# A change to a kernel

A Trainium2 kernel in raw Bass. Each change is traced through the code before it is run; then its result is given, and at the end why.

## The inputs

From the reference program:

~~~python
D_MODEL = 1024
BATCH = 1
SEQ = 1024
DEPTH = 2
CTX_LEN = 256
GRID_W = 64
MIX_W = D_MODEL
FOURIER_W = MIX_W // 4
FOURIER_GROUPS = 4
FOURIER_GD = FOURIER_W // FOURIER_GROUPS
POOL_W = MIX_W // 4
POOL_WINDOWS = (2, 4, 8, 16)
POOL_GD = POOL_W // len(POOL_WINDOWS)
ATTN_W = MIX_W - FOURIER_W - POOL_W
QK_DIM = 64
V_DIM = 2 * QK_DIM
N_HEADS = ATTN_W // V_DIM
QK_W = N_HEADS * 2 * QK_DIM
Q_BLOCK = 128
ROPE_THETA = 10000.0
EPS = 1e-6
A_OFF = 0
B_OFF = A_OFF + FOURIER_W
Q_OFF = B_OFF + POOL_W
K_OFF = Q_OFF + QK_W
V_OFF = K_OFF + QK_W
G_OFF = V_OFF + ATTN_W
IN_W = G_OFF + MIX_W
DEPTH_2 = 1
CHUNK = 64
SUB = 16
N_SUB = CHUNK // SUB
A_HEADS = 8
A_DK = 128
A_KEY = A_HEADS * A_DK
A_DV = D_MODEL // A_HEADS
B_HEADS = 4
B_KEY = D_MODEL // 2
B_DK = B_KEY // B_HEADS
B_DV = D_MODEL // B_HEADS
B_RANK = 16
B_GATE_NORM = 16.0
C_HEADS = 8
C_DK = 128
C_KEY = C_HEADS * C_DK
C_DV = D_MODEL // C_HEADS
C_CONV = 4
C_QKV = 2 * C_KEY + D_MODEL
D_FF = 4 * D_MODEL
def setup_inputs(seed=0):
    out = dict(first_inputs(seed))
    for name, value in second_inputs(seed + 1).items():
        if name != "x":
            out[name + "_2"] = value
    return out
def setup_inputs(seed=0):
    import zlib
    import numpy as np
    out = dict(_drawn_inputs(seed))
    spreads = {}
    factors = {'qk_norm_g': 8.0, 'lam_vecs': 2.81, 'subln_g': 3.789}
    for name, (base, spread) in spreads.items():
        noise = np.random.default_rng([zlib.crc32(name.encode()), seed]).standard_normal(out[name].shape)
        drawn = base * np.exp(spread * noise) if base else spread * noise
        out[name] = jnp.asarray(drawn.astype(out[name].dtype))
    for name, factor in factors.items():
        out[name] = (out[name] * factor).astype(out[name].dtype)
    return out
~~~

## The kernel

This version passes the check below. Parts that the changes do not touch are left out, as marked.

~~~python
from contextlib import ExitStack, contextmanager
import math
import concourse.bass as bass
import concourse.mybir as mybir
F32 = mybir.dt.float32
F32R = mybir.dt.float32r
ALU = mybir.AluOpType
ACT = mybir.ActivationFunctionType
AX = mybir.AxisListType
P = 128
D = 1024
KD = D // P
SEQ, CTX = 1024, 256
NT, NTC = SEQ // P, CTX // P
NTA = NT + NTC
DEPTH = 2
EPS = 1e-6
CH = 512
FW = 256
HEADS, QK, DV = 4, 64, 128
# ... lines 21 to 26 left out
NCK = SEQ // CK
# ... lines 28 to 41 left out
    before = nc.snapshot_sems()
# ... lines 43 to 45 left out
def modulations(C):
    nc, ins = C.nc, C.ins
    NCH = 3 * D // CH
# ... lines 49 to 56 stand in the diff
        w = sb("w", [P, NB, KD, CH])
        bm = sb("bm", [2, DEPTH, 3 * D])
        mrow = sb("mrow", [2, DEPTH, 3 * D])
        ng = sb("ng", [P, DEPTH, KD])
        lv = sb("lv", [P, DEPTH, 4, QK])
        lp = sb("lp", [P, DEPTH, 2, QK])
        ls = sb("ls", [P, DEPTH, 4])
        cr = sb("cr", [4 * 24, P])
        ps = st.enter_context(nc.psum_tensor("m_ps", [P, NB, CH], F32))
        psT = st.enter_context(nc.psum_tensor("m_psT", [P, DEPTH, 16, 2], F32))
        psC = st.enter_context(nc.psum_tensor("m_psC", [P, 4 * 24], F32))
# ... lines 68 to 83 left out
        block = st.enter_context(nc.Block())
        chunk = lambda n: (n // NCH, slice(n % NCH * CH, (n % NCH + 1) * CH))
        @block.sync
        def _(sp):
# ... lines 88 to 100 left out
            for l in range(DEPTH):
                for r in range(2):
                    sp.dma_start(bm[r:r + 1, l, :], ins["b_mod"][l:l + 1, :]).then_inc(s_b, 16)
            with nc.allow_non_contiguous_dma("4 KB of channel vectors each"):
                for l in range(DEPTH):
                    sp.dma_start(ng[:, l, :], ins["norm_g"][l].rearrange("(k p) -> p k", p=P)).then_inc(s_b, 16)
# ... lines 107 to 112 stand in the diff
            sp.dma_start(cr[:], ins["gdn_conv_2"][0].rearrange("j (s p) -> (j s) p", p=P)).then_inc(s_cr, 16)
            for n in range(NB, NCH + NB):
# ... lines 115 to 125 left out
            sp.wait_ge(s_gd, 16 * DEPTH)
# ... lines 127 to 142 left out
        def _(pe):
# ... lines 144 to 151 left out
            for m in range(0, N, 2):
# ... lines 153 to 156 left out
                for k in range(KD):
                    for n in (m, m + 1):
                        half = slice(HALF * (n % 2), HALF * (n % 2 + 1))
# ... lines 160 to 167 left out
        def _(dve):
# ... lines 169 to 177 left out
            def lam_sums():
                dve.wait_ge(s_lv, 16 * DEPTH)
# ... lines 180 to 184 left out
            def lams():
                dve.wait_ge(s_le, 1)
                for l in range(DEPTH):
                    dve.tensor_tensor(C.neglams[l][:], ls[:, l, 3:4], ls[:, l, 2:3], ALU.subtract)
                dve.drain()
                for l in range(DEPTH):
                    lam_init = 0.8 - 0.6 * math.exp(-0.3 * l)
                    dve.tensor_scalar(C.neglams[l][:], C.neglams[l][:], lam_init, None, ALU.subtract)
            dve.wait_ge(s_b, 16 * 3 * DEPTH)
# ... lines 194 to 203 left out
def norm_project(C, tag, x_in, norms, segs, gains=(), next_loads=None):
    nc, ins = C.nc, C.ins
    NB = 8
    SG = 4
    KH = KD // 2
    with ExitStack() as st:
        sb = lambda n, s, dt=F32: st.enter_context(nc.sbuf_tensor(f"{tag}_{n}", s, dt))
        sem = lambda n: nc.alloc_semaphore(f"{tag}_{n}")
        raw = sb("raw", [P, 2, KH, CH])
        wh = sb("wh", [P, 2, KH, CH], F32R)
# ... lines 214 to 221 stand in the diff
        full = sb("full", [P, 2, KD, P])
        ps = st.enter_context(nc.psum_tensor(f"{tag}_ps", [P, NB, CH], F32))
# ... lines 224 to 232 left out
        s_xl = [sem(f"x_loaded{b}") for b in range(XB)]
# ... lines 234 to 244 left out
        block = st.enter_context(nc.Block())
        normed = [(t, r) for t0, m, r in norms for t in range(t0, t0 + m)]
        NN = len(normed)
        part = lambda ap, half, t: ap[:, half * KH:(half + 1) * KH, t * P:(t + 1) * P]
        plan, n0, c0 = [], 0, 0
        for s in segs:
            chunks = s["w"].shape[1] // CH
            per = len(s["tiles"]) if s["kind"] == "token" else 2 * (CH // P)
# ... lines 253 to 263 left out
        def _(pe):
            def product(s, kh, j, u):
                for k in range(KH):
                    kk = kh * KH + k
                    for q, (first, second) in enumerate(((0, 0), (0, 1), (1, 0))):
                        h, w = (C.hi, C.lo)[first], (wh, wl)[second]
                        if s["kind"] == "token":
                            t = s["tiles"][j]
                            lhsT, rhs = h[:, kk, t * P:(t + 1) * P], w[:, kh, k, :]
                        else:
                            cc, half = j // 2, j % 2
# ... lines 275 to 327 left out
        def split_and_take(eng, split, take, units, boundary):
            for q, s in enumerate(plan):
                boundary(q, s)
                def step(i, b, more):
                    c = s["c0"] + s["group"] * i + b
                    if more:
                        eng.wait_ge(s_half, c + 1)
                        split(0, c + 1)
                    for j in units(s):
                        take(s, i, b * s["per"] + j)
                    if more:
                        eng.wait_ge(s_mm, s["n0"] + s["per"] * (s["group"] * i + b + 1))
                        split(1, c + 1)
# ... lines 341 to 353 left out
        def _(act):
            act.sem_inc(s_eA, NB // 2)
            def split(kh, c):
                act.wait_ge(s_raw[kh], 16 * (c + 1))
                act.copy(wh[:, kh], raw[:, kh]).then_inc(s_wh[kh], 1)
# ... lines 359 to 361 left out
            def boundary(q, s):
# ... lines 363 to 369 stand in the diff
                t, r = normed[i]
# ... lines 371 to 378 left out
                act.copy(part(C.hi, 0, t), full[:, i % 2, 0:KH]).then_inc(s_hA, 1)
# ... lines 380 to 389 stand in the diff
        @block.gpsimd
        def _(pool):
# ... lines 392 to 394 left out
            def rest(i):
                t = normed[i][0]
# ... lines 397 to 418 left out
        def _(dve):
            dve.sem_inc(s_eD, NB // 2)
            def split(kh, c):
                dve.wait_ge(s_wh[kh], c + 1)
                dve.tensor_tensor(wl[:, kh], raw[:, kh], wh[:, kh], ALU.subtract).then_inc(s_wl[kh], 1)
# ... lines 424 to 426 left out
            def scaled(i):
# ... lines 428 to 430 left out
                dve.tensor_scalar(xs[:, i % 2, :], xt[:, i % XB, :], rs[:, i:i + 1], None, ALU.mult).then_inc(s_xs, 1)
            def shape(i):
                t, r = normed[i]
# ... lines 434 to 445 left out
            for i in range(NN):
                shape(i)
                if i == 0:
                    for kh in range(2):
                        split(kh, 0)
# ... lines 451 to 455 left out
            split_and_take(dve, split, take, lambda s: () if s["act"] else range(1, s["per"], 2), boundary)
        @block.sync
        def _(sp):
# ... lines 459 to 461 left out
                sp.dma_start(raw[:, kh], s["wv"][:, kh * KH:(kh + 1) * KH, ds(chunk * CH, CH)]).then_inc(s_raw[kh], 16)
# ... lines 463 to 469 stand in the diff
                load(plan[0], kh, 0)
# ... lines 471 to 479 left out
            def step(s, i, b, target, chunk):
# ... lines 481 to 484 left out
                for j in range(s["per"]):
# ... lines 486 to 491 left out
                    if s["kind"] == "token":
                        t = s["tiles"][j]
                        dst = s["out"][t * P:(t + 1) * P, ds((s["group"] * i + b) * CH, CH)]
                    else:
                        cc, half = j // 2, j % 2
                        dst = s["out"][ds((s["group"] * i + b) * CH + cc * P, P), half * CH:(half + 1) * CH]
# ... lines 498 to 522 left out
def seven_products(C, x_in, first, groups, gains):
    nc, ins = C.nc, C.ins
    NB, SG, XB = 8, 4, 4
    KH = KD // 2
    NOPS, UN = 7, 14
    PAD, JOBS = 16, 3 * C_HEADS
    XS = (0, 4, 1, 3, 6, 5, 2)
    NQ = len(groups)
    NU = UN * NQ
    with ExitStack() as st:
        sb = lambda n, s, dt=F32, k=st: k.enter_context(nc.sbuf_tensor(f"p2_{n}", s, dt))
        sem = lambda n: nc.alloc_semaphore(f"p2_{n}")
        raw = C.spare[:].rearrange("p (b k n) -> p b k n", b=4, k=KH)
        R11, R12, R21, R22 = (raw[:, b] for b in range(4))
# ... lines 537 to 548 stand in the diff
        ms = sb("ms", [P, NT])
        rs = sb("rs", [P, NT])
        with ExitStack() as early:
            narrow = sb("narrow", [P, KD, 2 * RANK], F32, early)
            narrow_hi = sb("narrow_hi", [P, KD, 2 * RANK], F32R, early)
            narrow_lo = sb("narrow_lo", [P, KD, 2 * RANK], F32R, early)
        rows = sb("rows", [P, PAD + SEQ])
# ... lines 556 to 562 stand in the diff
        pt = ps[:, NB - 2:NB, :].rearrange("p b (k n) -> p (b k) n", n=P)
        s_raw = [sem(f"plain{h}_loaded") for h in range(2)]
# ... lines 565 to 571 left out
        s_xl = [sem(f"x_loaded{b}") for b in range(XB)]
# ... lines 573 to 639 left out
        z = rows[:, PAD:]
        job_at = {UN * q + p: n for n, (q, p) in enumerate(spots)}
        weight = lambda n, tap: C.cw[:, tap, n // C_HEADS, n % C_HEADS:n % C_HEADS + 1]
        taken = lambda tap: rows[:, PAD - 3 + tap:PAD - 3 + tap + SEQ]
# ... lines 644 to 650 left out
        def _(sp):
            pv = first["w"].rearrange("(k p) n -> p k n", p=P)
            def load(kh, c):
                sp.dma_start(plain[kh], pv[:, kh * KH:(kh + 1) * KH, c * CH:(c + 1) * CH]).then_inc(s_raw[kh], 16)
# ... lines 655 to 661 stand in the diff
            def store_plain(c, u):
                sp.wait_ge(s_eA if u % 2 == 0 else s_eD, 4 * c + u // 2 + 1)
# ... lines 664 to 683 left out
            with nc.allow_non_contiguous_dma("64-byte rows, 128 KB in all"):
# ... lines 685 to 700 left out
            def load_rows(n):
# ... lines 702 to 710 left out
                sp.dma_start(rows[:, PAD:], r[n % C_HEADS * P:(n % C_HEADS + 1) * P, :]).then_inc(s_rl, 16)
# ... lines 712 to 773 left out
        def _(pe):
# ... lines 775 to 863 left out
            for q in range(NQ):
                token = groups[q]["kind"] == "token"
                for i in range(NOPS):
# ... lines 867 to 870 left out
                    for u in range(2):
                        g = UN * q + 2 * i + u
                        pe.wait_ge(s_lo, g + 1)
                        for j in range(4):
# ... lines 875 to 877 left out
                            for k in range(2):
                                kk = 2 * u + k
                                for e, (a, b) in enumerate(((xh, th), (xh, tl), (xl, th))):
# ... lines 881 to 894 left out
        def _(act):
            def split(kh, c):
                act.wait_ge(s_raw[kh], 16 * (c + 1))
                act.copy(wh[kh][:], plain[kh]).then_inc(s_wh[kh], 1)
            def take(c, u):
                n = NB * c + u
                act.wait_ge(s_mm, n + 1)
                if n >= SG:
# ... lines 903 to 909 stand in the diff
                act.wait_ge(s_T, i + 1)
# ... lines 911 to 916 left out
                act.copy(part(xh, 0, i), full[:, i % 2, 0:KH]).then_inc(s_hA, 1)
            def sum_hi(n, b, src):
                act.wait_ge(s_sum, n)
                act.copy(xh[b][:], src).then_inc(s_sh, 1)
            def unit_hi(g):
# ... lines 922 to 930 left out
                act.copy(th[:, g % 2], (R11, T, R21, R12, R22, R11, R21)[i][:, 2 * u:2 * u + 2]).then_inc(s_hi, 1)
            def partial(q, j):
# ... lines 933 to 935 left out
                act.copy(U1[:, j, :], ps[:, 4 * (q % 2) + j, :]).then_inc(s_U, 1)
# ... lines 937 to 969 left out
                act.activation(cv[:], cv[:], ACT.Silu).then_inc(s_cs, 1)
# ... lines 971 to 980 stand in the diff
            split(0, 1)
# ... lines 982 to 984 left out
            split(1, 1)
# ... lines 986 to 990 left out
            sum_hi(1, 5, T[:])
            act.wait_ge(s_half, 2)
            sum_hi(3, 4, U2[:])
# ... lines 994 to 996 left out
            sum_hi(3, 3, U1[:])
# ... lines 998 to 1000 left out
            sum_hi(4, 6, T[:])
# ... lines 1002 to 1027 left out
        def _(pool):
# ... lines 1029 to 1031 left out
            def rest(i):
                pool.wait_ge(s_hA, i + 1)
                pool.tensor_tensor(part(xl, 0, i), full[:, i % 2, 0:KH], part(xh, 0, i), ALU.subtract).then_inc(s_lA, 1)
# ... lines 1035 to 1045 left out
            pool.memset(rows[:, 0:PAD], 0.0).then_inc(s_pad, 1)
# ... lines 1047 to 1060 left out
        def _(dve):
            def split(kh, c):
                dve.wait_ge(s_wh[kh], c + 1)
                dve.tensor_tensor(wl[kh][:], plain[kh], wh[kh][:], ALU.subtract).then_inc(s_wl[kh], 1)
# ... lines 1065 to 1070 left out
            def scaled(i):
# ... lines 1072 to 1074 left out
                dve.tensor_scalar(xs(i), xt(i), rs[:, i:i + 1], None, ALU.mult).then_inc(s_xs, 1)
            def shape(i):
# ... lines 1077 to 1083 left out
                dve.tensor_tensor(part(xl, 1, i), full[:, i % 2, KH:], part(xh, 1, i), ALU.subtract).then_inc(s_lD, 1)
# ... lines 1085 to 1092 left out
            def sum_lo(n, b, src):
                dve.wait_ge(s_sh, n)
                dve.tensor_tensor(xl[b][:], src, xh[b][:], ALU.subtract).then_inc(s_sl, 1)
            def unit_lo(g):
# ... lines 1097 to 1100 left out
                dve.tensor_tensor(tl[:, g % 2], (R11, T, R21, R12, R22, R11, R21)[i][:, 2 * u:2 * u + 2], th[:, g % 2], ALU.subtract).then_inc(s_lo, 1)
            def T1(q):
                for b in range(2):
                    dve.wait_ge(s_R[b], 16 * (q + 1))
                dve.tensor_tensor(R12, R12, R11, ALU.subtract).then_inc(s_T1, 1)
            def T2(q):
                dve.wait_ge(s_R[3], 16 * (q + 1))
                dve.drain()
                dve.tensor_tensor(T[:], R22, R12, ALU.subtract).then_inc(s_T2, 1)
            def T3(q):
                dve.drain()
                dve.tensor_tensor(R11, T[:], R11, ALU.subtract).then_inc(s_T3, 1)
            def T4(q):
                dve.drain()
                dve.tensor_tensor(R21, R21, T[:], ALU.subtract).then_inc(s_T4, 1)
            def joined(q, i, j):
# ... lines 1117 to 1126 left out
                dve.tensor_tensor(to, (U2 if i in (3, 6) else U1)[:, j, :], product, ALU.add).then_inc(s_C, 1)
                if i == 5:
                    dve.tensor_tensor(U2[:, j, :], U2[:, j, :], product, ALU.add).then_inc(s_C, 1)
# ... lines 1130 to 1144 left out
            for i in range(NT):
                shape(i)
                if i == 0:
                    for kh in range(2):
                        split(kh, 0)
                if i + 2 < NT:
                    scaled(i + 2)
            split(0, 1)
            for u in range(1, NB, 2):
                take(0, u)
            split(1, 1)
# ... lines 1156 to 1162 left out
            chain(T[:], (xh[0][:], None), (xh[6][:], sub), (xl[0][:], add), (xl[6][:], sub)).then_inc(s_sum, 1)
            sum_lo(1, 5, T[:])
            chain(U1[:], (xh[6][:], None), (xh[2][:], add), (xl[6][:], add), (xl[2][:], add)).then_inc(s_sum, 1)
            chain(U2[:], (U1[:], None), (xh[0][:], sub), (xl[0][:], sub)).then_inc(s_sum, 1)
            sum_lo(2, 4, U2[:])
            T1(0)
            chain(T[:], (xh[1][:], None), (U2[:], sub), (xl[1][:], add)).then_inc(s_sum, 1)
            for u in range(1, NB, 2):
                take(1, u)
            sum_lo(3, 3, U1[:])
            sum_lo(4, 6, T[:])
            T2(0)
            for g in range(NU):
                q, i, u = g // UN, g % UN // 2, g % 2
                if g % UN == 2:
# ... lines 1178 to 1188 stand in the diff
                        joined(q, i, j)
                if g == 4:
# ... lines 1191 to 1198 left out
def prepare_space(C, l):
    nc, ins = C.nc, C.ins
    tiles = NT if l == DEPTH - 1 else NTA
    NR = 3
# ... lines 1203 to 1205 left out
    own = [("flip", [P, P]), ("G1n", [P, 2, P]), ("ytx", [P, 2, 2, CH + 8]), ("rev", [P, 2, FW]), ("dftc", [P, 2, NTC, CTX]),
           ("band", [P, 5, 4, P]), ("wfb", [P, 2, P]), ("wpb", [P, 2, P]), ("psc", [P, 2, P]), ("G", [P, 2, 2, P]),
           ("ytc", [P, 2, 2, CTX]), ("sq", [P, 2, 2 * 512]), ("ss", [P, 2, 16]), ("rs", [P, 2, 16]), ("nrm", [P, 2, 2 * 512]),
           ("t1", [P, 2 * 512]), ("mixf", [P, tiles, 2 * FW]), ("dft1", [P, NT, CH])]
    early = [("ab", [P, tiles, 2 * FW]), ("dft0", [P, NT, CH]), ("raw", [P, NR, 2 * 512]), ("nyq", [P, 8]), ("chan", [P, 2, P]),
             ("gq", [P, 2, QK]), ("cg", [P, 2, NT, QK]), ("sg", [P, 2, NT, QK])]
    kept = 4 * (2 * HEADS * (SEQ + CTX))
    busy = 4 * (2 * KD * (SEQ + CTX) + 3 * KD * CH + 4 * CH)
    with ExitStack() as st:
        sb = lambda n, s: st.enter_context(nc.sbuf_tensor(f"f{l}_{n}", s, F32))
# ... lines 1216 to 1218 left out
        F.tensors += [sb(n, s) for n, s in early]
    ab, dft0, raw, nyq, chan, gq, cg, sg = F.tensors[len(own):]
    sem = lambda n: nc.alloc_semaphore(f"f{l}_{n}")
# ... lines 1222 to 1249 left out
def prepare(C, l, F):
    nc, ins = C.nc, C.ins
    last = l == DEPTH - 1
    tiles = NT if last else NTA
    NR = F.NR
    with ExitStack() as st:
        sem = lambda n: nc.alloc_semaphore(f"f{l}_{n}")
# ... lines 1257 to 1260 left out
        py = lambda d: ps[:, d % 2, :]
# ... lines 1262 to 1265 left out
        pr = lambda t: ps[:, t % 2, 0:FW]
# ... lines 1267 to 1285 left out
        s_o = sem("branch_out")
# ... lines 1287 to 1292 left out
        HALF = NT // 2
# ... lines 1294 to 1299 left out
        def _(sp):
# ... lines 1301 to 1322 left out
            sp.wait_ge(s_st, 16 * tiles)
        @block.tensor
        def _(pe):
# ... lines 1326 to 1371 left out
            def turned_rows(t):
# ... lines 1373 to 1379 left out
                from_columns(pr(t), lambda g, c: ytx[:, g, c, k:k + P], negated).then_inc(s_r, 1)
            def branch_out(t):
                n = at[t]
                if n < 2:
                    pe.wait_ge(s_pc, tiles)
# ... lines 1385 to 1396 left out
                mm.then_inc(s_o, 1)
# ... lines 1398 to 1440 left out
        def _(act):
            def squares(n):
# ... lines 1443 to 1446 left out
                act.activation(sq[:, n % 2, a:z], raw[:, n % NR, a:z], ACT.Square).then_inc(s_sq, 1)
# ... lines 1448 to 1458 left out
            def take_context_dft(d):
                g, c = d // 2, d % 2
                act.wait_ge(s_y, UX + d + 1)
                act.copy(ytc[:, g, c, :], py(d)[:, 0:CTX]).then_inc(s_yc, 1)
# ... lines 1463 to 1465 left out
            def take_turned(t):
                act.wait_ge(s_r, turned.index(t) + 1)
                if t >= 6:
                    act.wait_ge(s_o, at[t - 2] + 1)
                act.copy(rev[:, t % 2, :], pr(t)).then_inc(s_rc, 1)
            def take_out(t):
                act.wait_ge(s_o, at[t] + 1)
# ... lines 1473 to 1530 left out
        def _(dve):
# ... lines 1532 to 1547 left out
            def normed(n):
# ... lines 1549 to 1580 left out
            for n in range(NTA):
                normed(n)
                if n + 2 < NTA:
                    sums(n + 2)
def attention_out(C, l, x_in, x_out):
    nc, ins = C.nc, C.ins
    SCALE = QK ** -0.5
# ... lines 1588 to 1593 stand in the diff
        wh = sb("wh", [P, KD, D], F32R)
        wl = sb("wl", [P, KD, D], F32R)
        yTh = sb("yTh", [P, 2, KD, P], F32R)
        yTl = sb("yTl", [P, 2, KD, P], F32R)
        pr = sb("pr", [P, 2, 2, SEQ + CTX])
# ... lines 1599 to 1613 left out
        sq = up
        xt = sb("xt", [P, 2, D])
        gate = sb("gate", [P, D])
        ps = st.enter_context(nc.psum_tensor(f"a{l}_ps", [P, 8, CH], F32))
        scx = lambda m: ps[:, 2 * m:2 * m + 2, :].rearrange("p a b -> p (a b)")
        scc = lambda m: ps[:, 4, m * CTX:(m + 1) * CTX]
# ... lines 1620 to 1639 left out
        s_o = sem("pv_done")
# ... lines 1641 to 1654 left out
        for n in range(HEADS * (tiles + 2)):
# ... lines 1656 to 1659 left out
            if n < U:
# ... lines 1661 to 1665 left out
        def _(sp):
# ... lines 1667 to 1673 left out
            def load_x(t):
                if t >= 2:
                    sp.wait_ge(s_xs[t % 2], 16 * (t // 2))
                sp.dma_start(xt[:, t % 2, :], x_in(t)).then_inc(s_x[t % 2], 16)
            def store_x(t):
                sp.wait_ge(s_xu, t + 1)
                sp.dma_start(x_out(t), xt[:, t % 2, :]).then_inc(s_xs[t % 2], 16)
# ... lines 1681 to 1688 left out
                load_x(t)
            sp.dma_start(gate[:], C.gate_dram[l][0].partition_broadcast(P)).then_inc(s_gate, 16)
# ... lines 1691 to 1696 stand in the diff
                if t + 2 < tiles:
                    load_x(t + 2)
            for b in range(2):
                sp.wait_ge(s_xs[b], 16 * (tiles // 2))
        @block.tensor
        def _(pe):
            def scores(n):
# ... lines 1704 to 1708 left out
                pe.matmul(scc(0), lhs(0), rhs(0, SEQ, SEQ + CTX), start=True, stop=True).then_inc(s_c, 1)
# ... lines 1710 to 1715 left out
                pe.matmul(scc(1), lhs(1), rhs(1, SEQ, SEQ + CTX), start=True, stop=True).then_inc(s_s, 1)
            def turn_y(t):
                pe.wait_ge(s_y, t + 1)
                for r in range(2):
                    if r == 0:
                        pe.wait_ge(s_tc, ring_y[t])
                    else:
                        pe.wait_ge(s_oc, min(U, HEADS * (t + 1) + 2))
# ... lines 1724 to 1748 left out
            def values(n):
# ... lines 1750 to 1759 left out
                mm.then_inc(s_o, 1)
            def product(t, half, part):
                if part == 0:
                    if 2 * t + half > 0:
                        pe.wait_ge(s_up, 2 * t + half)
# ... lines 1765 to 1775 left out
            for n in range(HEADS * (tiles + 2)):
# ... lines 1777 to 1784 left out
                to, half, part = out_piece(t, h)
# ... lines 1786 to 1790 left out
        def _(act):
# ... lines 1792 to 1807 left out
            def take_y(t):
                for r in range(2):
                    act.wait_ge(s_t, ring_y[t] + r + 1)
                    if t >= 2 and r == 0:
                        act.wait_ge(s_po, 2 * (t - 1))
                    act.copy(yTh[:, t % 2, 4 * r:4 * r + 4, :].rearrange("p a b -> p (a b)"), tp(r)).then_inc(s_tc, 1)
# ... lines 1814 to 1840 left out
        def _(dve):
# ... lines 1842 to 1876 left out
            def take(n):
                t, h = unit(n)
                dve.wait_ge(s_o, n + 1)
                dve.tensor_scalar(oa[:, t % 2, h * DV:(h + 1) * DV], tp(1)[:, 0:P], ri[:, n % 2, 0:1], None, ALU.mult).then_inc(s_oc, 1)
            def sums(t):
# ... lines 1882 to 1884 left out
                dve.tensor_reduce(ms[:, t % 2, :], sq[:].rearrange("p (h n) -> p h n", h=HEADS), AX.X, ALU.add).then_inc(s_ms, 1)
# ... lines 1886 to 1906 left out
            def update(t, half):
                b, c = t % 2, slice(half * CH, (half + 1) * CH)
                dve.wait_ge(s_po, 2 * t + half + 1)
# ... lines 1910 to 1922 left out
            def split_y(t):
                for r in range(2):
                    dve.wait_ge(s_tc, ring_y[t] + r + 1)
                    two = (slice(None), t % 2, slice(4 * r, 4 * r + 4))
                    dve.tensor_tensor(yTl[two], tp(r).rearrange("p (a b) -> p a b", b=P), yTh[two], ALU.subtract).then_inc(s_yl, 1)
            maxima(0)
            for n in range(HEADS * (tiles + 2)):
# ... lines 1930 to 1940 left out
                to, half, part = out_piece(t, h)
# ... lines 1942 to 1954 left out
def gated_linear(C):
    nc, ins = C.nc, C.ins
    H = A_HEADS + B_HEADS
    VA, VB = D // A_HEADS, D // B_HEADS
    LV = 6
    NB = LV + 2
# ... lines 1961 to 1972 left out
    with ExitStack() as st:
        sb = lambda n, s, dt=F32: st.enter_context(nc.sbuf_tensor(f"g_{n}", s, dt))
        sem = lambda n: nc.alloc_semaphore(f"g_{n}")
# ... lines 1976 to 1994 left out
        sq = sb("sq", [P, 2, VB])
# ... lines 1996 to 2023 left out
        s_o = sem("o_done")
# ... lines 2025 to 2055 left out
        def _(sp):
            def load(n):
                b = n % 3
                if n >= 3:
                    sp.wait_ge(s_o, NP * (n - 2))
# ... lines 2061 to 2072 left out
            def load_v(n):
                dv = width(n)
                v0 = N_AI + n * dv if first(n) else N_BV + (n - A_HEADS) * dv
                if n >= 2:
                    sp.wait_ge(s_o, NP * (n - 1))
# ... lines 2078 to 2113 left out
        def _(act):
# ... lines 2115 to 2122 left out
            def exps(p):
# ... lines 2124 to 2126 left out
                if hf >= RING and j == 0:
                    act.wait_ge(s_o, HP * (hf - RING + 1))
# ... lines 2129 to 2156 left out
            for m in range(M):
# ... lines 2158 to 2166 left out
                act.wait_ge(s_o, m + 1)
# ... lines 2168 to 2189 left out
        def _(dve):
# ... lines 2191 to 2212 left out
            def mask(m):
# ... lines 2214 to 2216 left out
                if m >= 2:
                    dve.wait_ge(s_o, m - 1)
                dve.tensor_reduce(am[:, m % 2], products[:].rearrange("p l t -> p t l"), AX.X, ALU.add).then_inc(s_am, 1)
            def states(m):
# ... lines 2221 to 2223 left out
                if m >= 2:
                    dve.wait_ge(s_o, m - 1)
# ... lines 2226 to 2286 left out
        def _(pe):
# ... lines 2288 to 2348 left out
            def outputs(m):
# ... lines 2350 to 2364 left out
                mm.then_inc(s_o, 1)
# ... lines 2366 to 2390 left out
def gated_delta(C):
    nc, ins = C.nc, C.ins
# ... lines 2393 to 2397 left out
    with ExitStack() as st:
        sb = lambda n, s: st.enter_context(nc.sbuf_tensor(f"d_{n}", s, F32))
        sem = lambda n: nc.alloc_semaphore(f"d_{n}")
# ... lines 2401 to 2405 left out
        cv, sq = C.conv, C.squares
# ... lines 2407 to 2455 left out
        def _(sp):
# ... lines 2457 to 2480 left out
            def first_factors(h):
                c = h * CK
                done = STEPS * (h - 1)
                for b, (rows, c0), step in ((0, (C.pn_dram, N_AG + c), 4), (3, (C.pn_dram, N_BG + c), 3), (2, (C.o_dram[1], c), 5), (1, (C.pn_dram, N_M + c), 6)):
                    if h > 0:
                        sp.wait_ge(s["multiplied"], done + step)
                    sp.dma_start(TG[b], columns(rows, c0)).then_inc(s_tg[b], 16)
# ... lines 2488 to 2514 left out
        def _(act):
# ... lines 2516 to 2520 left out
            def rows(g, bank):
# ... lines 2522 to 2532 left out
            def tokens_step(g, step):
# ... lines 2534 to 2540 left out
                elif step == 0:
# ... lines 2542 to 2544 left out
                    act.activation(sq[:], qk[:], ACT.Square).then_inc(s["qk_squared"], 1)
# ... lines 2546 to 2721 left out
        def _(dve):
# ... lines 2723 to 2743 left out
            def square_sums(g):
                dve.wait_ge(s["qk_squared"], g + 1)
                dve.tensor_reduce(ss[:], sq[:], AX.X, ALU.add).then_inc(s["sums"], 1)
            def normed(g):
# ... lines 2748 to 2845 left out
        def _(pe):
# ... lines 2847 to 2852 left out
            def rows(g, bank):
# ... lines 2854 to 2999 left out
def closing(C, out):
    nc, ins = C.nc, C.ins
    KH = KD // 2
    HT = NT // 2
    NQ = FF // D
    NOPS, UN, ADDS = 7, 14, 28
# ... lines 3006 to 3013 left out
    def layout(tag, *items):
        with ExitStack() as k:
            return [k.enter_context(nc.sbuf_tensor(f"z{tag}_{n}", s, dt)) for n, s, dt in items]
    with ExitStack() as st:
        sem = lambda n: nc.alloc_semaphore(f"z_{n}")
# ... lines 3019 to 3025 left out
        (raw, xh3, xl3, xh5, xl5, th, tl, T, xh1, xl1, xh2, xl2, xh4, xl4, xl6, stg, U2, U1, xh6) = layout(
            "u", ("raw", [P, 4, KH, CH], F32), ("xh3", quad, R), ("xl3", quad, R), ("xh5", quad, R), ("xl5", quad, R),
            ("th", [P, 2, 2, CH], R), ("tl", [P, 2, 2, CH], R), ("T", quad, F32), ("xh1", quad, R), ("xl1", quad, R), ("xh2", quad, R),
            ("xl2", quad, R), ("xh4", quad, R), ("xl4", quad, R), ("xl6", quad, R), ("stg", quad, F32), ("U2", quad, F32), ("U1", quad, F32),
            ("xh6", quad, R))
# ... lines 3031 to 3036 left out
        xh, xl = (xh0, xh1, xh2, xh3, xh4, xh5, xh6), (xl0, xl1, xl2, xl3, xl4, xl5, xl6)
# ... lines 3038 to 3065 left out
        s_o = sem("merge_product_done")
# ... lines 3067 to 3077 left out
        s_xl = sem("x_lo")
# ... lines 3079 to 3123 left out
        def _(sp):
# ... lines 3125 to 3128 left out
            def load_x(t):
# ... lines 3130 to 3132 left out
                sp.dma_start(xr[:, t % 2, :], C.x_dram[DEPTH - 1][t * P:(t + 1) * P, :]).then_inc(s_x[t % 2], 16)
# ... lines 3134 to 3231 left out
        def _(pe):
# ... lines 3233 to 3239 left out
            def product(t, h):
# ... lines 3241 to 3246 left out
                mm.then_inc(s_o, 1)
# ... lines 3248 to 3298 left out
            for n in range(2 * NP - 1):
                if n < NOPS:
                    pe.wait_ge(s_xl, READY[n])
# ... lines 3302 to 3322 left out
        def _(act):
            def take_y(t):
                if t >= 2:
                    act.wait_ge(s_o, 2 * (t - 1))
                act.wait_ge(s_T, t + 1)
                act.copy(yh[:, t % 2], pt).then_inc(s_Tc, 1)
            def square(t):
                act.wait_ge(s_o, 2 * t + 2)
# ... lines 3331 to 3334 left out
            def norm_rows(t):
                act.wait_ge(s_xf, t + 1)
                if t > 0:
                    act.wait_ge(s_nT, t)
                act.activation(xs[:], xr[:, t % 2, :], ACT.Square, accum_out=nms[:, t % 2, 0:1]).then_inc(s_nm, 1)
                act.wait_ge(s_nr, t + 1)
                act.activation(xs[:], xr[:, t % 2, :], ACT.Copy, scale=nms[:, t % 2, 1:2]).then_inc(s_nx, 1)
# ... lines 3342 to 3347 left out
            def x_hi(b, src):
                act.copy(xh[b][:], src[:]).then_inc(s_xh, 1)
# ... lines 3350 to 3366 left out
            def partial(q, j):
# ... lines 3368 to 3372 left out
                act.copy(U1[:, j, :], tile(NOPS * q, j)).then_inc(s_U, 1)
# ... lines 3374 to 3376 left out
            def row_sums(t, half, rows):
                act.activation(waste, rows[:, t % HT, :], ACT.Square, accum_out=ms[:, t, half:half + 1]).then_inc(s_sq, 1)
                act.drain()
            act.wait_ge(C.s_w_out, 16)
# ... lines 3381 to 3387 stand in the diff
                if t >= 2:
                    norm_take(t - 2)
# ... lines 3390 to 3392 left out
                if t == NT - 1:
                    act.wait_ge(s_T, NT)
                    unit_hi(0)
# ... lines 3396 to 3403 stand in the diff
            for n in range(ALL):
# ... lines 3405 to 3427 left out
                elif n == 5:
                    act.wait_ge(s_xl, 6)
# ... lines 3430 to 3458 left out
        def _(pool):
            def norm_root(t):
                pool.wait_ge(s_nm, t + 1)
                inverse_root(C, pool, nms[:, t % 2, 1:2], nms[:, t % 2, 0:1], D).then_inc(s_nr, 1)
            def row_root(t, sums):
                pool.wait_ge(s_sq, sums)
                pool.tensor_tensor(ms[:, t, 2:3], ms[:, t, 0:1], ms[:, t, 1:2], ALU.add)
# ... lines 3466 to 3474 stand in the diff
                pool.wait_ge(s_r, n + 1)
# ... lines 3476 to 3484 left out
        def _(dve):
# ... lines 3486 to 3492 left out
            def x_lo(n, b, src):
                dve.wait_ge(s_xh, n)
                dve.tensor_tensor(xl[b][:], src[:], xh[b][:], ALU.subtract).then_inc(s_xl, 1)
# ... lines 3496 to 3513 left out
            def T1(q):
                for b in range(2):
                    dve.wait_ge(s_R[b], 16 * (q + 1))
                dve.tensor_tensor(R12, R12, R11, ALU.subtract).then_inc(s_T1, 1)
            def T2(q):
                dve.wait_ge(s_R[3], 16 * (q + 1))
                dve.drain()
                dve.tensor_tensor(T[:], R22, R12, ALU.subtract).then_inc(s_T2, 1)
            def T3(q):
                dve.drain()
                dve.tensor_tensor(R11, T[:], R11, ALU.subtract).then_inc(s_T3, 1)
            def T4(q):
                dve.wait_ge(s_R[2], 16 * (q + 1))
                dve.drain()
                dve.tensor_tensor(R21, R21, T[:], ALU.subtract).then_inc(s_T4, 1)
# ... lines 3529 to 3563 left out
            def joined(q, i, j):
# ... lines 3565 to 3567 left out
                if i == 2 or i == 3:
                    to = (U2 if i == 2 else U1)[:, j, :]
# ... lines 3570 to 3574 left out
                dve.tensor_tensor(to, (U2 if i in (3, 6) else U1)[:, j, :], tile(n, j), ALU.add).then_inc(s_C, 1)
                if i == 5:
                    dve.tensor_tensor(U2[:, j, :], U2[:, j, :], tile(n, j), ALU.add).then_inc(s_C, 1)
# ... lines 3578 to 3582 left out
            def gain(rows, half):
                dve.tensor_tensor(rows[:], rows[:], post[:, half * CH:(half + 1) * CH].unsqueeze(1).to_broadcast(quad), ALU.mult)
# ... lines 3585 to 3592 left out
            def split_y(t):
                dve.wait_ge(s_Tc, t + 1)
                if t >= 2:
                    dve.wait_ge(s_o, 2 * (t - 1))
                dve.tensor_tensor(yl[:, t % 2], pt, yh[:, t % 2], ALU.subtract).then_inc(s_Tl, 1)
            for half in range(2):
# ... lines 3599 to 3605 stand in the diff
                    split_y(t + 1)
                if t == NT - 2:
                    x_lo(1, 0, A11)
                if t == NT - 1:
                    dve.wait_ge(s_o, 2 * NT - 2)
                    unit_lo(0)
                    dve.wait_ge(s_o, 2 * NT - 1)
                    x_lo(2, 1, A12)
                    dve.wait_ge(s_o, 2 * NT)
                    unit_lo(1)
                tail_y(t)
            early, late = slice(0, 3 * P), slice(3 * P, CH)
            dve.wait_ge(s_nc, NT - 1)
            x_sums(early, False)
            for n in range(ALL):
# ... lines 3621 to 3630 left out
                if n == 0:
# ... lines 3632 to 3634 left out
                    fourth_sum(early)
# ... lines 3636 to 3692 left out
def second_block(C, out, x_in):
    nc, ins = C.nc, C.ins
    C.pt_dram = nc.dram_tensor("pt_dram", (T_BF + B_HEADS * P, SEQ), F32, kind="Internal").ap()
    C.pn_dram = nc.dram_tensor("pn_dram", (SEQ, N_M + 3 * D), F32, kind="Internal").ap()
    C.row_dram = nc.dram_tensor("row_dram", (2, C_HEADS * NCK, CK), F32, kind="Internal").ap()
    C.o_dram = [nc.dram_tensor(f"o{b}_dram", (SEQ, D), F32, kind="Internal").ap() for b in "abc"]
    with ExitStack() as s2:
        sb = lambda n, shape, dt=F32, k=s2: k.enter_context(nc.sbuf_tensor(n, shape, dt))
        C.ab = sb("ab2", [P, NT, 2 * C_HEADS])
        C.sums = sb("sums", [P, 8 + 4 * NT])
        s4 = s2.enter_context(ExitStack())
        spare = sb("spare", [P, KD * D], F32, s4)
        C.normed = spare[:, B_HEADS * SEQ:].rearrange("p (b c n) -> p b c n", b=2, c=NCK)
        C.gates = spare[:].rearrange("p (b c n) -> p b c n", b=8, c=NCK)
        C.s_cv = [nc.alloc_semaphore(f"d_convolved_loaded{b}") for b in range(2)]
        with fresh_semaphores(nc):
            with ExitStack() as s3:
# ... lines 3710 to 3712 left out
                C.s_lt_in = [nc.alloc_semaphore(f"g_log_decay_loaded{b}") for b in range(2)]
                C.s_in = [nc.alloc_semaphore(f"g_head_loaded{b}") for b in range(3)]
# ... lines 3715 to 3732 left out
        with fresh_semaphores(nc):
            C.s_w_out = nc.alloc_semaphore("w_out_loaded")
# ... lines 3735 to 3737 left out
def tables():
# ... lines 3739 to 3765 left out
    half = QK // 2
# ... lines 3767 to 3791 left out
def build(nc, ins, out):
    C = Shared()
    C.nc, C.ins = nc, ins
    C.x_dram = [nc.dram_tensor(f"x{l}_dram", (SEQ + CTX, D), F32, kind="Internal").ap() for l in range(DEPTH)]
    def input_rows(t):
        return ins["x"][0, t * P:(t + 1) * P, :] if t < NT else ins["ctx"][0, (t - NT) * P:(t - NT + 1) * P, :]
    def stored_rows(l):
        return lambda t: C.x_dram[l][t * P:(t + 1) * P, :]
    x_of = [input_rows] + [stored_rows(l) for l in range(DEPTH)]
    C.p_dram = nc.dram_tensor("p_dram", (SEQ + CTX, INW), F32, kind="Internal").ap()
    with ExitStack() as st:
        sb = lambda n, s, k=st: k.enter_context(nc.sbuf_tensor(n, s, F32))
        C.ident = sb("ident", [P, P])
        C.minus_half = sb("minus_half", [P, 16])
        C.n_eps = sb("n_eps", [P, len(NORMED), 16])
        C.ones = sb("ones", [P, P])
        C.shifts = [sb(f"shift{l}", [P, 2, KD]) for l in range(DEPTH)]
        C.scales = [sb(f"scale{l}", [P, 2, KD]) for l in range(DEPTH)]
        C.neglams = [sb(f"neglam{l}", [P, 16])[:, 0:1] for l in range(DEPTH)]
        C.zero_shift = sb("zero_shift", [P, 2, KD])
        C.mix_scale = sb("mix_scale", [P, 2, KD])
        C.mlp_scale = sb("mlp_scale", [P, 2, KD])
        C.bg = sb("bg", [P, 16])
        C.wg = sb("wg", [RANK, B_HEADS * P])
# ... lines 3816 to 3826 stand in the diff
                    C.hi = s2.enter_context(nc.sbuf_tensor(f"hi{l}", [P, KD, SEQ + CTX], F32R))
                    C.lo = s2.enter_context(nc.sbuf_tensor(f"lo{l}", [P, KD, SEQ + CTX], F32R))
                    w = ins["w_in"][l]
                    c = slice(K0, G0) if last else slice(0, INW)
                    norm_project(C, f"p{l}", x_of[l], [(0, NT, 0), (NT, NTC, 1)], [
                                         dict(w=w, out=C.p_dram, kind="token", tiles=range(NT)),
                                         dict(w=w[:, c], out=C.p_dram[:, c], kind="token", tiles=range(NT, NTA))], next_loads=space.next_loads)
                with ExitStack() as s1:
                    C.qT = sb(f"qT{l}", [P, HEADS, SEQ + CTX], s1)
                    C.kT = sb(f"kT{l}", [P, HEADS, SEQ + CTX], s1)
# ... lines 3837 to 3842 stand in the diff
        "ln_mlp_post_2", "w_in_2", "hgrn_lb_logits_2", "gla_w_gk_2", "gla_b_gk_2", "gdn_conv_2",
        "gdn_a_log_2", "gdn_dt_bias_2", "hgrn_onorm_2", "gla_onorm_2", "gdn_onorm_2", "w_out_2",
        "w_up_2", "w_down_2"]
def kernel(**inputs):
# ... lines 3847 to 3852 left out
    ins = {n: nc.dram_tensor(n, a.shape, F32, kind="ExternalInput").ap() for n, a in arrays.items()}
    out = nc.dram_tensor("out", (1, SEQ, D), F32, kind="ExternalOutput").ap()
# ... lines 3855 to 3857 left out
~~~

## The check

Each version is built for the chip and then run in the instruction-level simulator with its race detector on. The run must end, and the outputs must be finite and agree with the reference within bounds. A version can fail by a data race, a semaphore race, a deadlock, NaN or inf, wrong values, a read of memory that it has not written, or a refusal by the build. The simulator fills memory that was never written with NaN and refuses most reads of bytes that still belong to an earlier tile.

## Change 1, to the kernel above

~~~diff
--- before.py
+++ after.py
@@ -49,8 +49,11 @@
     NB = 4
     N = DEPTH * NCH
     with ExitStack() as st:
-        sb = lambda n, s: st.enter_context(nc.sbuf_tensor(f"m_{n}", s, F32))
+        sb = lambda n, s, k=st: k.enter_context(nc.sbuf_tensor(f"m_{n}", s, F32))
         sem = lambda n: nc.alloc_semaphore(f"m_{n}")
+        with ExitStack() as early:
+            sb("below", [P, 2 * KD * (SEQ + CTX) + 3 * KD * CH + 4 * CH + D], early)
+            C.first_x = sb("first_x", [P, 4, D], early)
         cT = sb("cT", [P, KD, 2])
         HALF = P // 2
         sc = sb("sc", [P, KD, HALF])
@@ -107,6 +110,7 @@
             for n in range(2, NB):
                 load(n)
             sp.dma_start(C.ident[:], ins["t_ident"]).then_inc(s_id, 16)
+            sp.dma_start(C.first_x[:], ins["x"][0, 0:4 * P, :].rearrange("(t p) n -> p t n", p=P)).then_inc(C.s_first[0], 16)
             for l in range(DEPTH):
                 sp.dma_start(lv[:, l], ins["lam_vecs"][l].rearrange("a b -> (a b)").partition_broadcast(P)
                              .rearrange("p (a b) -> p a b", a=4)).then_inc(s_lv, 16)
@@ -214,8 +218,9 @@
         wl = sb("wl", [P, 2, KH, CH], F32R)
         stg = sb("stg", [P, SG, CH])
         XB = 4
-        xt = sb("xt", [P, XB, D])
         sq = sb("sq", [P, D])
+        sb("rows", [P, XB, D])
+        xt = C.first_x
         ms = sb("ms", [P, NTA])
         rs = sb("rs", [P, NTA])
         xs = sb("xs", [P, 2, D])
@@ -363,7 +368,10 @@
                 if s["act"]:
                     act.wait_ge(s_eD, s["n0"] // 2 + NB // 2)
             def square(i):
-                act.wait_ge(s_xl[i % XB], 16 * (i // XB + 1))
+                if i < XB:
+                    act.wait_ge(C.s_first_x, 16)
+                else:
+                    act.wait_ge(s_xl[i % XB], 16 * (i // XB))
                 act.activation(sq[:], xt[:, i % XB, :], ACT.Square, accum_out=ms[:, i:i + 1]).then_inc(s_ms, 1)
                 act.drain()
             def shape(i):
@@ -380,10 +388,11 @@
             square(0)
             square(1)
             for i in range(NN):
+                if i == 0:
+                    split(0, 0)
                 shape(i)
                 if i == 0:
-                    for kh in range(2):
-                        split(kh, 0)
+                    split(1, 0)
                 for n in squared(i):
                     square(n)
             split_and_take(act, split, take, lambda s: range(0, s["per"], 1 if s["act"] else 2), boundary)
@@ -463,7 +472,8 @@
             def load_x(i):
                 if i >= XB:
                     sp.wait_ge(s_xs, i - XB + 1)
-                sp.dma_start(xt[:, i % XB, :], x_in(normed[i][0])).then_inc(s_xl[i % XB], 16)
+                if i >= XB:
+                    sp.dma_start(xt[:, i % XB, :], x_in(normed[i][0])).then_inc(s_xl[i % XB], 16)
             for i in range(2):
                 load_x(i)
             for kh in range(2):
@@ -537,12 +547,16 @@
         th = sb("th", [P, 2, 2, CH], F32R)
         tl = sb("tl", [P, 2, 2, CH], F32R)
         stg = sb("stg", [P, SG, CH])
+        xh, xl = [None] * 7, [None] * 7
+        xl[3], xh[4] = sb("xl3", [P, KH, CH], F32R), sb("xh4", [P, KH, CH], F32R)
+        T = sb("T", [P, KH, CH])
+        for b in (0, 1, 2):
+            xh[b], xl[b] = sb(f"xh{b}", [P, KH, CH], F32R), sb(f"xl{b}", [P, KH, CH], F32R)
+        xh[3] = sb("xh3", [P, KH, CH], F32R)
         U1 = sb("U1", [P, KH, CH])
         U2 = sb("U2", [P, KH, CH])
-        T = sb("T", [P, KH, CH])
-        xh, xl = [None] * 7, [None] * 7
-        for b in (0, 1, 2, 3, 4, 6):
-            xh[b], xl[b] = sb(f"xh{b}", [P, KH, CH], F32R), sb(f"xl{b}", [P, KH, CH], F32R)
+        xl[4] = sb("xl4", [P, KH, CH], F32R)
+        xh[6], xl[6] = sb("xh6", [P, KH, CH], F32R), sb("xl6", [P, KH, CH], F32R)
         with ExitStack() as early:
             full = sb("full", [P, 2, KD, P], F32, early)
         xh[5], xl[5] = sb("xh5", [P, KH, CH], F32R), sb("xl5", [P, KH, CH], F32R)
@@ -556,7 +570,7 @@
         cv = C.low
         wh, wl = (xh[4], xh[3]), (xl[4], xl[3])
         plain = (R21, R22)
-        xt = lambda i: (U1, U2)[i % XB // 2][:, 2 * (i % 2):2 * (i % 2) + 2, :].rearrange("p a b -> p (a b)")
+        xt = lambda i: C.first_x[:, i % XB, :]
         xs = lambda i: T[:, 2 * (i % 2):2 * (i % 2) + 2, :].rearrange("p a b -> p (a b)")
         sq = C.low
         ps = st.enter_context(nc.psum_tensor("p2_ps", [P, NB, CH], F32))
@@ -655,7 +669,8 @@
             def load_x(i):
                 if i >= XB:
                     sp.wait_ge(s_xs, i - XB + 1)
-                sp.dma_start(xt(i), x_in(i)).then_inc(s_xl[i % XB], 16)
+                if i >= XB:
+                    sp.dma_start(xt(i), x_in(i)).then_inc(s_xl[i % XB], 16)
             def load_block(q, b):
                 v = groups[q]["w"].rearrange("(k p) n -> p k n", p=P)
                 sp.dma_start(raw[:, b], v[:, (b // 2) * KH:(b // 2 + 1) * KH, (b % 2) * CH:(b % 2 + 1) * CH]).then_inc(s_R[b], 16)
@@ -903,7 +918,10 @@
                     act.wait_ge(s_st[u % SG], 16 * (n // SG))
                 act.copy(stg[:, u % SG, :], ps[:, u, :]).then_inc(s_eA, 1)
             def square(i):
-                act.wait_ge(s_xl[i % XB], 16 * (i // XB + 1))
+                if i < XB:
+                    act.wait_ge(C.s_first_x, 16)
+                else:
+                    act.wait_ge(s_xl[i % XB], 16 * (i // XB))
                 act.activation(sq[:], xt(i), ACT.Square, accum_out=ms[:, i:i + 1]).then_inc(s_ms, 1)
                 act.drain()
             def shape(i):
@@ -971,10 +989,11 @@
             square(0)
             square(1)
             for i in range(NT):
+                if i == 0:
+                    split(0, 0)
                 shape(i)
                 if i == 0:
-                    for kh in range(2):
-                        split(kh, 0)
+                    split(1, 0)
                 for n in squared(i):
                     square(n)
             act.wait_ge(s_half, 1)
@@ -1178,11 +1197,11 @@
                     T3(q)
                 elif g % UN == 4:
                     T4(q)
-                elif g % UN == 12 and q + 1 < NQ:
-                    T1(q + 1)
                 elif g % UN == 13 and q + 1 < NQ:
                     T2(q + 1)
                 unit_lo(g + 2)
+                if g % UN == 12 and q + 1 < NQ:
+                    T1(q + 1)
                 if u == 1 and i >= 1:
                     dve.drain()
                     for j in range(4):
@@ -1588,6 +1607,7 @@
     lam_init = 0.8 - 0.6 * math.exp(-0.3 * l)
     tiles = NT if l == DEPTH - 1 else NTA
     U = HEADS * tiles
+    next_at = 0 if l < DEPTH - 1 else 680
     with ExitStack() as st:
         sb = lambda n, s, dt=F32: st.enter_context(nc.sbuf_tensor(f"a{l}_{n}", s, dt))
         sem = lambda n: nc.alloc_semaphore(f"a{l}_{n}")
@@ -1691,6 +1711,10 @@
             for t in range(tiles):
                 if t + 2 < tiles:
                     load(t + 2)
+                if t == tiles - 1:
+                    sp.wait_ge(s_o, U)
+                    C.first_x = pr[:].rearrange("p a b n -> p (a b n)")[:, next_at:next_at + 4 * D].rearrange("p (t n) -> p t n", t=4)
+                    sp.dma_start(C.first_x, C.x_dram[l][0:4 * P, :].rearrange("(t p) n -> p t n", p=P)).then_inc(C.s_first[l + 1], 16)
                 store_x(t)
                 if t == NT - 1 and tiles > NT:
                     sp.dma_start(gate[:], C.gate_dram[l][1].partition_broadcast(P)).then_inc(s_gate, 16)
@@ -3381,7 +3405,8 @@
             for half in range(2):
                 for kh in range(2):
                     act.copy(wh[half][kh][:], quarter(w, half, kh)).then_inc(s_wh, 1)
-            take_y(0)
+                if half == 0:
+                    take_y(0)
             for t in range(NT):
                 if t + 1 < NT:
                     take_y(t + 1)
@@ -3396,8 +3421,10 @@
                     unit_hi(1)
                     act.wait_ge(s_o, 2 * NT - 1)
                     x_hi(1, A12)
+                if t == NT - 1:
+                    norm_rows(t - 1)
                 square(t)
-                if t >= 1:
+                if 1 <= t < NT - 1:
                     norm_rows(t - 1)
             norm_take(NT - 2)
             norm_rows(NT - 1)
@@ -3466,9 +3493,11 @@
                 pool.drain()
                 inverse_root(C, pool, ms[:, t, 3:4], ms[:, t, 2:3], D).then_inc(s_rs, 1)
             for t in range(NT):
+                if t == NT - 1:
+                    norm_root(t - 1)
                 pool.wait_ge(s_sm, t + 1)
                 inverse_root(C, pool, ms2[:, t % 2, 1:2], ms2[:, t % 2, 0:1], D).then_inc(s_ss, 1)
-                if t >= 1:
+                if 1 <= t < NT - 1:
                     norm_root(t - 1)
             norm_root(NT - 1)
             def squared(n):
@@ -3599,7 +3628,8 @@
                 for kh in range(2):
                     dve.wait_ge(s_wh, 2 * half + kh + 1)
                     dve.tensor_tensor(quarter(wl, half, kh), quarter(w, half, kh), wh[half][kh][:], ALU.subtract).then_inc(s_wl, 1)
-            split_y(0)
+                if half == 0:
+                    split_y(0)
             dve.wait_ge(s_post, 16)
             for t in range(NT):
                 if t + 1 < NT:
@@ -3816,11 +3846,13 @@
         C.cw = sb("cw", [P, 4, 3, C_HEADS])
         C.mix_dram = nc.dram_tensor("mix_dram", (SEQ + CTX, 2 * FW), F32, kind="Internal").ap()
         C.gate_dram = [nc.dram_tensor(f"gate{l}_dram", (2, D), F32, kind="Internal").ap() for l in range(DEPTH)]
+        C.s_first = [nc.alloc_semaphore(f"first_rows_loaded{l}") for l in range(DEPTH + 1)]
         with fresh_semaphores(nc):
             modulations(C)
         for l in range(DEPTH):
             last = l == DEPTH - 1
             C.shift, C.scale, C.neglam = C.shifts[l], C.scales[l], C.neglams[l]
+            C.s_first_x = C.s_first[l]
             with fresh_semaphores(nc):
                 space = prepare_space(C, l)
                 with ExitStack() as s2:
@@ -3837,6 +3869,7 @@
                     prepare(C, l, space)
                     C.v_sb = sb(f"v{l}", [P, NTA, 512], s1)
                     attention_out(C, l, x_of[l], x_of[l + 1])
+        C.s_first_x = C.s_first[DEPTH]
         second_block(C, out, x_of[DEPTH])
 _INS = ["x", "c", "ctx", "c_ctx", "norm_g", "w_mod", "b_mod", "w_in", "w_fourier", "w_pool", "pool_scale",
         "qk_norm_g", "lam_vecs", "subln_g", "w_out", "ln_mix_pre_2", "ln_mix_post_2", "ln_mlp_pre_2",
~~~

### Trace

1. Hunks in order.
- modulations: padding `below`, `C.first_x` [P,4,D], both released early; one more DMA on `C.s_first[0]`.
- norm_project: `sq` and the x rows swap places; `xt = C.first_x`; `square` waits on `C.s_first_x` for i < 4; act `split(0, 0)` moves before `shape(0)`; `load_x` is empty for i < 4.
- seven_products: layout of U1, U2, T, xh, xl; `xt`, `load_x`, `square` and the split order as above; `T1(q + 1)` moves behind `unit_lo(g + 2)`.
- attention_out: `next_at`; a DMA into `pr` after `s_o`.
- closing: `take_y(0)` and `split_y(0)` move between the halves; `norm_rows(6)` and `norm_root(6)` move ahead of the last square and its root.
- build: `C.s_first`, three semaphores, and `C.s_first_x`.

2. First rows for l = 0: do address and lifetime agree? `below` holds 2·8·1280 + 3·8·512 + 2048 + 1024 = 20480 + 12288 + 2048 + 1024 = 35840 floats, so `first_x` covers 35840..39936 above the common base. norm_project allocates hi and lo (20480), raw, wh, wl (12288), stg (2048), sq (1024): 35840, then `rows` of 4096 floats. The two coincide, as nothing is allocated in `st` between modulations and C.hi, and prepare_space opens its own ExitStack. Inside modulations the tensors after `early` take w 16384, bm 6144, mrow 6144 and about 1500 smaller floats, some 30200 in all, below 35840. None of them touches the rows in flight.

3. Semaphore and loop for norm_project. `C.s_first[0]` gets one +16, and `square(0..3)` waits for 16. The Trainium skill says only the full 16 means that all data landed, which is the value waited for. NN = 10. For i = 4, sp waits `s_xs` ≥ 1 (row 0 scaled), loads row 0, `s_xl[0]` becomes 16, and `square(4)` waits 16·(4//4) = 16. For i = 7: `s_xl[3]` ≥ 16. For i = 8: 32 after the second load of row 0; i = 9 likewise on slot 1. Counts match. `scaled` reads `xt` on the vector engine; its printed operand `rs[:, i:i + 1]` derives from `ms`, hence from the square. Its waits are left out.

4. Does the swap of sq and rows disturb `next_loads`? Early tensors of prepare_space seem meant to lie beyond `busy` = 34816 floats; the placing lines are left out. The pair sq plus rows spans 34816..39936 both before and after. For l = 1, `ab` has 4096 floats, so on that placing the last 1024 of the span would fall under dft0: formerly sq, now row 3. Row 3 is last read by `scaled(7)`, before the last `xs`/`full` users that would lie further up under dft0. The wait of `next_loads` is not printed, so only this much can be said.

5. Moved act split in norm_project: `act.wait_ge(s_raw[kh], 16 * (c + 1))` depends on the sync queue, whose printed order is two `load_x` calls, now empty, then `load(plan[0], kh, 0)`. Act needs nothing from the vector engine there, while the vector engine reaches `split(kh, 0)` after `shape(0)`. No cycle: act finishes split 0, then shape 0, then split 1.

6. attention_out, l = 0: where is `pr`? qT, kT and v are 5120 each = 15360; wh and wl 16384; yTh and yTl 4096; sum 35840. With `next_at` = 0 this equals norm_project's rows. `pr` has 2·2·1280 = 5120 floats; 680 + 4096 = 4776 fits.

7. Is `pr` free when the DMA starts? `sp.wait_ge(s_o, U)` waits until all U value products completed; `mm.then_inc(s_o, 1)` is attached to the matmul, which the Trainium skill treats as firing on completion. Turning of probabilities precedes each unit's products, so earlier users are behind that count as far as printed. Can sp hang there? At t = tiles−1 all loads were issued and only the last store remains, which values do not need. For l = 0 the gate reload sits at t = 7, before t = 9. No hang.

8. Is the DRAM source complete? The DMA reads rows 0..511 of `C.x_dram[l]`, written by `store_x(0..3)`. Queue order alone would not settle it, as a DMA that reads bytes an earlier DMA writes is not ordered behind it by the queue. `load_x(4)` waits `s_xs[0]` ≥ 32 (stores 0 and 2), and `load_x(5)` waits `s_xs[1]` ≥ 32 (stores 1 and 3). Both run on sp by t = 3, and tiles−1 is 7 or 9. Closed by `sp.wait_ge(s_xs[t % 2], 16 * (t // 2))`.

9. Second block's address, l = 1: 35840 + 680 = 36520. There, ab2 takes 128 and sums 40 floats (168); spare 8192; then unseen s3 tensors. In p2: th, tl, stg 6144; xl3, xh4, T 6144; three pairs 12288; xh3 2048: 26624. 168 + 8192 + 26624 = 34984, leaving 1536 for the unseen s3 tensors. `C.low` as square scratch and convolution row would account for 1024 if allocated there; 512 would remain, and 680 is exactly 168 + 512. U1 and U2 together are 4096 floats, the size of the rows. The constant is consistent with rows on U1 and U2, the old location of `xt`; the 1536 itself is not printed. The set of tensors is the same fifteen, so the total does not grow.

10. On that placing, who writes U1 or U2 before the rows are used? The first is `chain(U1[:], ...)` on the vector engine, after all eight `shape` calls; xs is T and sq is C.low, elsewhere. Early act split writes xh[4], before xh0, apart from the rows. NT = 8: `square(4..7)` waits 16, one load per slot. Fine.

11. T1 move: at g = 14q+12, `unit_lo(g + 2)` handles i = 0, u = 0 of q+1, which reads R11 and th, not R12. Was T1's wait on `s_R[0]` its protection? th comes from act's `unit_hi`, which reads the same R11 first; its wait lines are left out. If it waited on `s_T1` there would be a cycle, but operand 0 is raw R11, while R12 as changed by T1 is operand 3, so such a wait has no purpose. T2 at 13 begins with `dve.drain()` after T1, so R12 is settled.

12. Closing, y: act copies half 0, takes y(0), copies half 1; the vector engine splits half 0 after `s_wh` 1 and 2, then `split_y(0)` after `s_Tc` 1. Counters of `s_wh` stay 1..4. A cycle would need PE to await half 1's splits before the first turn; those PE lines are left out.

13. Closing, last norm: act at t = 7 does `norm_take(5)`, then `norm_rows(6)`, which needs `s_xf` ≥ 7 from t = 6's `tail_y`, `s_nT` ≥ 6, and `s_nr` ≥ 7. Pool at t = 7 now calls `norm_root(6)` before `s_sm` ≥ 8, so it waits `s_nm` ≥ 7, given inside `norm_rows(6)`. Both engines moved together; with only act moved they would block. Rows 0..5 run in trips 1..6, row 6 in trip 7, row 7 after: each once. The scratch of `square` is in left-out lines; were it `xs`, square(7) would meet PE's reading of row 6.

14. Weighing: no printed line yields a failure. Riskiest access is the DMA into `pr` for the next block; `sp.wait_ge(s_o, U)` frees the bytes and act's wait for 16 guards the reads. Remaining doubt lies in the unseen 1536 floats, `unit_hi`'s wait and `square`'s scratch. Forecast: it passes.

Verdict before the run: it passes the check (chance of passing: 80 in 100).

### Result

The version passed the check.

## Why change 1 passed

A near version read memory that it had not written, or went out of bounds:

~~~text
RuntimeError: Attempt to read data for sbuf tensor p0_xt (id: 69) accessed memory that's potentially conflicting with
  - m_first_x (line 52, 
~~~

From that version to this one:

~~~diff
--- before.py
+++ after.py
@@ -54,5 +54,5 @@
         with ExitStack() as early:
             sb("below", [P, 2 * KD * (SEQ + CTX) + 3 * KD * CH + 4 * CH + D], early)
-            first_x = sb("first_x", [P, 4, D], early)
+            C.first_x = sb("first_x", [P, 4, D], early)
         cT = sb("cT", [P, KD, 2])
         HALF = P // 2
@@ -111,5 +111,5 @@
                 load(n)
             sp.dma_start(C.ident[:], ins["t_ident"]).then_inc(s_id, 16)
-            sp.dma_start(first_x[:], ins["x"][0, 0:4 * P, :].rearrange("(t p) n -> p t n", p=P)).then_inc(C.s_first[0], 16)
+            sp.dma_start(C.first_x[:], ins["x"][0, 0:4 * P, :].rearrange("(t p) n -> p t n", p=P)).then_inc(C.s_first[0], 16)
             for l in range(DEPTH):
                 sp.dma_start(lv[:, l], ins["lam_vecs"][l].rearrange("a b -> (a b)").partition_broadcast(P)
@@ -220,5 +220,6 @@
         XB = 4
         sq = sb("sq", [P, D])
-        xt = sb("xt", [P, XB, D])
+        sb("rows", [P, XB, D])
+        xt = C.first_x
         ms = sb("ms", [P, NTA])
         rs = sb("rs", [P, NTA])
@@ -570,5 +571,5 @@
         wh, wl = (xh[4], xh[3]), (xl[4], xl[3])
         plain = (R21, R22)
-        xt = lambda i: (U1, U2)[i % XB // 2][:, 2 * (i % 2):2 * (i % 2) + 2, :].rearrange("p a b -> p (a b)")
+        xt = lambda i: C.first_x[:, i % XB, :]
         xs = lambda i: T[:, 2 * (i % 2):2 * (i % 2) + 2, :].rearrange("p a b -> p (a b)")
         sq = C.low
@@ -1713,6 +1714,6 @@
                 if t == tiles - 1:
                     sp.wait_ge(s_o, U)
-                    first_x = pr[:].rearrange("p a b n -> p (a b n)")[:, next_at:next_at + 4 * D].rearrange("p (t n) -> p t n", t=4)
-                    sp.dma_start(first_x, C.x_dram[l][0:4 * P, :].rearrange("(t p) n -> p t n", p=P)).then_inc(C.s_first[l + 1], 16)
+                    C.first_x = pr[:].rearrange("p a b n -> p (a b n)")[:, next_at:next_at + 4 * D].rearrange("p (t n) -> p t n", t=4)
+                    sp.dma_start(C.first_x, C.x_dram[l][0:4 * P, :].rearrange("(t p) n -> p t n", p=P)).then_inc(C.s_first[l + 1], 16)
                 store_x(t)
                 if t == NT - 1 and tiles > NT:
@@ -3493,7 +3494,9 @@
                 inverse_root(C, pool, ms[:, t, 3:4], ms[:, t, 2:3], D).then_inc(s_rs, 1)
             for t in range(NT):
+                if t == NT - 1:
+                    norm_root(t - 1)
                 pool.wait_ge(s_sm, t + 1)
                 inverse_root(C, pool, ms2[:, t % 2, 1:2], ms2[:, t % 2, 0:1], D).then_inc(s_ss, 1)
-                if t >= 1:
+                if 1 <= t < NT - 1:
                     norm_root(t - 1)
             norm_root(NT - 1)
~~~

The easiest place to break was the name under which the prefetched rows are read. In `modulations` they are written into the tensor `first_x`, which is allocated in an `early` stack that closes before `norm_project` runs.

The near version kept that handle local and read the rows through a new tensor, `xt = sb("xt", [P, XB, D])`. The offsets agree: `below` is 35840 floats, and C.hi, C.lo, raw, wh, wl, stg and sq are also 35840. The simulator still refused `p0_xt`, because its bytes belonged to `m_first_x`. Equal addresses did not help.

The passing version stores `C.first_x`, writes the DMA through it and sets `xt = C.first_x`. The `sb("rows", [P, XB, D])`, whose result is kept in no variable, only reserves the bytes. The same device carries the later transfers: `C.first_x` becomes a view of `pr`, and the second block reads `C.first_x[:, i % XB, :]` instead of U1 and U2. Whether the near version would also have been refused there is not run. The near version also lacks the move of `norm_root` on the pool engine in `closing`, although `norm_rows` had already moved on act. By step 13 the two engines would then block, but the message reports the earlier refused read and not this.

The deciding rule is the check's, shown by the message: most reads of bytes that still belong to an earlier tile are refused, and this one was. Order is kept by `act.wait_ge(C.s_first_x, 16)` before the first reads, and by `sp.wait_ge(s_o, U)` before `pr` is overwritten.

On a chip. No chip run of this version is shown, and a pass in the simulator leaves that open.

The trace in hindsight. The forecast was right. Steps 2, 3, 7 and 8 carried it: address, completion wait, release of `pr` and stored rows. Their sums recount, 35840 for both layouts included. Step 11 has one slip: `T2` does not begin with `dve.drain()`, but waits on `s_R[3]` first and then drains, still before it reads R12.

Step 2 stopped at equal addresses. It never said that `xt = C.first_x` is what makes the read legal, although the near version failed with equal addresses, so the deciding reason is missing.

Steps 4, 9, 11, 12 and 13 rested in part on left-out lines. Step 9's 1536 floats for lines not printed was a guess. The pass settles, for the simulator only, that its doubts about those floats, the wait in `unit_hi` and the scratch of `square` hide no fault that the check catches.

To carry over. When a prefetch crosses from one allocation scope to another, check that the later reads use the handle that was written, and not just a new tensor at the same offset; then check the completion wait and that nothing else writes the bytes between.
